# A change to a kernel

A Trainium2 kernel in raw Bass. Each change is traced through the code before it is run; then its result is given, and at the end why.

## The inputs

From the reference program:

~~~python
D_MODEL = 1024
BATCH = 1
SEQ = 512
DEPTH = 1
ATTN_WIDTH = D_MODEL // 2
ATTN_HEAD_DIM = 64
ATTN_QK_DIM = ATTN_HEAD_DIM // 2
ATTN_HEADS = ATTN_WIDTH // ATTN_HEAD_DIM
POOL_WIDTH = D_MODEL // 4
POOL_WINDOWS = (2, 4, 8, 16)
POOL_GROUPS = len(POOL_WINDOWS)
POOL_GROUP_DIM = POOL_WIDTH // POOL_GROUPS
CONV_WIDTH = D_MODEL // 4
CONV_GROUPS = 4
CONV_K = 3
MIX_WIDTH = ATTN_WIDTH + POOL_WIDTH + CONV_WIDTH
IN_WIDTH = 3 * ATTN_WIDTH + POOL_WIDTH + 3 * CONV_WIDTH
D_FF = ((8 * D_MODEL // 3 + 255) // 256) * 256
Q_BLOCK = 128
EPS = 1e-6
HEAD_DIM = 64
NA_HEADS = 8
NB_HEADS = 8
NB_KV_HEADS = 2
GRID_W = 64
NA_KH_MAX = 8
NA_KW = 16
WIN = 128
BLOCK = 128
ROPE_THETA = 10000.0
D_FF_2 = 2816
WIDTH_A = NA_HEADS * HEAD_DIM
WIDTH_BQ = NB_HEADS * HEAD_DIM
WIDTH_BKV = NB_KV_HEADS * HEAD_DIM
D_IN = 3 * WIDTH_A + WIDTH_BQ + 2 * WIDTH_BKV + 2 * D_MODEL
_drawn_inputs = setup_inputs
def setup_inputs(seed=0):
    out = dict(first_inputs(seed))
    for name, value in second_inputs(seed + 1).items():
        if name != "x":
            out[name + "_2"] = value
    return out
def setup_inputs(seed=0):
    import zlib
    import numpy as np
    out = dict(_drawn_inputs(seed))
    spreads = {}
    factors = {'lambda_q1': 8.0,
     'lambda_k1': 8.0,
     'lambda_q2': 5.505,
     'lambda_k2': 8.0,
     'ffn1_norm_2': 6.576,
     'mix_norm_2': 8.0,
     'na_rpb_2': 8.0,
     'sink_logit_2': 8.0,
     'ffn2_norm_2': 19.583,
     'final_norm_2': 7.539}
    for name, (base, spread) in spreads.items():
        noise = np.random.default_rng([zlib.crc32(name.encode()), seed]).standard_normal(out[name].shape)
        drawn = base * np.exp(spread * noise) if base else spread * noise
        out[name] = __import__('jax').numpy.asarray(drawn.astype(out[name].dtype))
    for name, factor in factors.items():
        out[name] = (out[name] * factor).astype(out[name].dtype)
    return out
~~~

## The kernel

This version passes the check below. Parts that the changes do not touch are left out, as marked.

~~~python
from contextlib import ExitStack, contextmanager
import concourse.bass as bass
import numpy as np
from concourse import mybir
P = 128
T = 512
D = 1024
KD = D // P
TT = T // P
FF = 2816
KF = FF // P
HALF = KF // 2
H = 8
DQ1 = 32
DH = 64
# ... lines 16 to 25 left out
EPS = 1e-6
FAR = 1e30
PAD = GRID - NEAR_COLS
LAMBDA_INIT = 0.2
# ... lines 30 to 34 left out
VECTORS = [("b_ada", 48), ("c", 8), ("g_mix", 8), ("g_subln", 4), ("pool_scale", 2), ("conv_w", 6),
           ("g_ffn", 8), ("g_final", 8), ("ffn1_norm_2", 8), ("mix_norm_2", 8), ("ffn2_norm_2", 8),
           ("final_norm_2", 8)]
ROW_OF, _at = {}, 0
for _name, _rows in VECTORS:
    ROW_OF[_name] = _at
    _at += _rows
N_ROWS = _at
SH1, SC1, GT1, SH2, SC2, GT2 = (KD * j for j in range(6))
# ... lines 44 to 79 left out
def repeat(eng, times, slopes):
    before = [(c, c.n, s) for c, s in slopes]
    with eng.Fori(0, times) as i:
        for c, _, s in before:
            c.i, c.slope = i, s
        yield i
    for c, n, s in before:
        assert c.n - n == s, (c.n - n, s)
        c.n, c.i = n + s * times, None
def program(nc, ins, out):
    ctx = ExitStack()
    with ctx:
        def sem(name):
            return ctx.enter_context(nc.semaphore(name))
        BASE = 16512
        END = nc.sbuf_usable_end
# ... lines 96 to 104 left out
        def region(start, limit, items):
            at, got = start, []
            for name, shape, dt in items:
                size = int(np.prod(shape[1:])) * BYTES
                got.append(place(name, shape, dt, at))
                at += size + (-size % 32)
                assert at <= limit, (name, at, limit)
            return got, at
# ... lines 113 to 121 left out
        ident = place("ident", [P, P])
        turn_m = place("turn_m", [P, P])
        rows = place("rows", [P, P])
        vcol = place("vcol", [P, P])
        modc = place("modc", [P, N_MOD])
        scale1 = place("scale1", [P, KD])
        scale2 = place("scale2", [P, KD])
        gff = place("gff", [P, KD])
        cact = place("cact", [P, KD])
        small = place("small", [P, 32])
        rcol = place("rcol", [P, 16])
        lamrow = place("lamrow", [P, 200])
# ... lines 134 to 140 left out
        sub8 = place("sub8", [P, 4])
# ... lines 142 to 146 left out
        OVER = area["at"]
        BIG_SIZE = 2 * KF * T * BYTES
        BIG = END - BIG_SIZE
        BIG -= BIG % 32
        BIG_END = BIG + BIG_SIZE
        eps = small[:, 0:1]
        mean_d = small[:, 1:2]
        one_col = small[:, 2:3]
        neg_lam = small[:, 3:4]
        sink = small[:, 4:12]
        neg_sink = small[:, 14:22]
        mean_h = small[:, 12:14]
# ... lines 159 to 169 stand in the diff
            ("dist", [P, 2 * T - P], F32)])
        y_side = place("y_side", [P, 4, T], F32, at1)
        (wpool_bd,), _ = region(at1 + 4 * T * BYTES, BIG_END, [("wpool_bd", [P, 2, P], F32)])
        (pool_u, pool_s, pool_d, conv_c, conv_u), _ = region(OVER, BIG, [
# ... lines 174 to 176 left out
        count_sb = rs_half[:, :], rs_fin[:, :]
# ... lines 178 to 183 left out
        (qa, ka, vp, vb, qb, near, rel, wt2, za, p2), _ = region(BIG2, END, [
            ("qa", [P, 4, T], F32), ("ka", [P, 4, T], F32), ("vp", [P, 7, T], F32), ("vb", [P, TT, P], F32),
            ("qb", [P, 4, T], F32), ("near", [P, 2, 2, 3, ROWS * 2 * COLS], F32), ("rel", [P, 2, ROWS * SPAN], F32),
            ("wt2", [P, 2, 10, P], F32), ("za", [P, KD, T], F32), ("p2", [P, 2, 2, 3 * P], F32)])
# ... lines 188 to 194 left out
        (m_lo, t_sa, t_sb, t_m), _ = region(NEAR_AT, ZA_AT, [
            ("m_lo", [P, KD, T], F32R), *((n, [P, T], F32) for n in ("t_sa", "t_sb", "t_m"))])
        o_tok = place("o_tok", [P, TT, D], at=BIG)
        psum = ctx.enter_context(nc.psum_tensor("psum", [P, 8, T], F32))
# ... lines 199 to 202 left out
        S_V, S_Q0, S_MIX1 = 0, 4, 6
        S_OUT1 = 20
        S_GU = [28, 88, 198]
        S_DN = [72, 132, 242]
# ... lines 207 to 213 stand in the diff
            return HALF if any(a <= s < a + 2 * KD for a in S_DN) else KD
        def pieces_of(s):
# ... lines 216 to 222 left out
        rows_landed, x_landed, const_landed = sem("rows_landed"), sem("x_landed"), sem("const_landed")
        lam_landed, dist_landed, table_landed = sem("lam_landed"), sem("dist_landed"), sem("table_landed")
# ... lines 225 to 233 stand in the diff
        consts_set, lam_set = sem("consts_set"), sem("lam_set")
        lam_exp, lam_prod = sem("lam_exp"), sem("lam_prod")
        cact_set, x_rms, xn_set, mod_set, x_root = sem("cact_set"), sem("x_rms"), sem("xn_set"), sem("mod_set"), sem("x_root")
        h_high, h_whole, h_ready = sem("h_high"), sem("h_whole"), sem("h_ready")
        v_high = sem("v_high")
        least_set, expd, ratio_set, combined = sem("least_set"), sem("expd"), sem("ratio_set"), sem("combined")
        sub_added, sub_root = sem("sub_added"), sem("sub_root")
        pads_set, pooled, conved = sem("pads_set"), sem("pooled"), sem("conved")
        o_squared, sub_scaled, y_set = sem("o_squared"), sem("sub_scaled"), sem("y_set")
        squared, summed = sem("squared"), sem("summed")
        cols_set, scale_set, root2 = sem("cols_set"), sem("scale_set"), sem("root2")
        scaled_x = sem("scaled_x")
        gate_scaled, gate_act, hid_set, hid_high, hid_ready = (sem(n) for n in (
# ... lines 247 to 259 left out
        bank, before, full, free_at = {}, {}, {}, {}
        last_turn, n_full, n_free = {}, [0] * 8, [0] * 8
        def plan(name, b, complete=None, read=None):
            if complete is None:
                n_full[b] += 1
                complete = (filled[b], n_full[b])
            if read is None:
                n_free[b] += 1
                read = (emptied[b], n_free[b])
            bank[name], before[name], full[name], free_at[name] = b, last_turn.get(b), complete, read
            last_turn[b] = name
        def plan_slab(name, b, s, read=None):
            plan(name, b, (w_used, s + 1), read)
# ... lines 273 to 283 stand in the diff
        plan_slab(("slab", S_Q0), 7, S_Q0)
        plan_slab(("slab", S_Q0 + 1), 6, S_Q0 + 1)
# ... lines 286 to 351 left out
        for i in range(TT):
            if i == TT - 1:
                plan(("sum", "last"), 6)
            for half in range(2):
                plan(("fin", i, half), 2 * i + half)
        def along(value, n, i=None, step=1):
            v = value(n)
# ... lines 359 to 365 stand in the diff
        def unit2(u):
            windowed, c, i = u < UN2 // 2, u % (UN2 // 2) // 4, u % 4
            return windowed, c, i, list(range(max(0, i - 1), min(TT, i + 2)))
        def width2(u):
            windowed, _, _, kts = unit2(u)
# ... lines 371 to 373 left out
        def slots2(u):
            windowed, _, i, _ = unit2(u)
# ... lines 376 to 384 left out
        def wait_filled(eng, name, n=None, i=None, step=1):
            key = name if n is None else (*name, n)
            s_, v = full[key]
            if i is not None:
                v = along(lambda m: full[(*name, m)][1], n, i, step)
            eng.wait_ge(s_, v)
# ... lines 391 to 396 stand in the diff
            def bank_of(name):
                return bank[name]
            def take(name, n=None, i=None, step=1):
                key = name if n is None else (*name, n)
                if i is not None:
                    key = (*name, n)
                    assert before[key] == (*name, n - step)
                    pe.wait_ge(free_at[key][0], along(lambda m: free_at[(*name, m)][1], n - step, i, step))
                elif before[key] is not None:
                    pe.wait_ge(*free_at[before[key]])
                return bank[key]
# ... lines 408 to 415 left out
            def chunk(o, s, js, xs, ready=None, start=True, stop=True):
                last = None
                for n, (j, (b_hi, b_lo)) in enumerate(zip(js, xs)):
                    if ready is not None:
                        pe.wait_ge(ready[0], ready[1] + n + 1)
                    w = tile(s, j)
# ... lines 422 to 428 stand in the diff
            def turned(src, name):
                for k in range(KD):
                    b = take((name, k))
# ... lines 432 to 464 stand in the diff
                last.then_inc(filled[b], 1)
# ... lines 466 to 477 left out
            def whole(name, s, xs=hs, ready=None):
                await_slab(s)
                b = take(name)
# ... lines 481 to 488 stand in the diff
                    await_slab(s)
                    take(("slab", s))
                b = bank_of(("slab", s))
# ... lines 492 to 494 left out
            for t in range(UN1 + 1):
                if t < UN1:
                    c, i = t // 4, t % 4
                    if i == 0:
                        for n, kind in enumerate("qk"):
                            wait_emptied(pe, ("slab", S_MIX1 + KINDS1.index((kind, c)) if c else S_Q0 + n))
# ... lines 501 to 605 left out
            def ffn(f, between):
                s0 = S_GU[f]
                h0 = 8 * GEN[f"ffn{f}"]
                def pair(n, i=None):
                    for key, sl in (("gate", 0), ("up", 1)):
                        await_slab(s0 + 2 * n + sl, i, 2)
                        b = take((key, f), n, i)
                        chunk(psum[:, b, :], s0 + sl, range(KD), hs, (h_ready, h0)).then_inc(w_used, 1)
                        if n == 0 and sl == 0:
                            between()
                def down_pair(n0, i=None):
                    for n in (n0, n0 + 1):
                        for half in range(2):
# ... lines 619 to 621 left out
                            ks = range(HALF * half, HALF * half + HALF)
# ... lines 623 to 670 left out
            for i in range(TT):
                for k in range(KD):
                    w = tile(s, k)
                    last = three(psum[:, b, P * i:P * i + P], h_hi[:, k, P * i:P * i + P], h_lo[:, k, P * i:P * i + P],
# ... lines 675 to 680 stand in the diff
            whole("kb", S_PROJ2 + 5)
            for c in range(4):
                whole(("qb", c), S_QB + c)
# ... lines 684 to 765 left out
            for i in range(TT):
                if i == TT - 1:
                    token_sums("last", "down2")
                for half in range(2):
                    b = take(("fin", i, half))
                    for k in range(4):
                        kk = 4 * half + k
                        pe.wait_ge(o_final, kk + 1)
                        last = pe.transpose(psum[:, b, P * k:P * k + P], o_scaled[:, kk, P * i:P * i + P], ident[:, :])
                    last.then_inc(filled[b], 1)
        @block.sync
# ... lines 777 to 787 stand in the diff
            def raw(s, j0=0, j1=KD, n=P):
                return w_raw[:, s % 2, j0 * P:j1 * P].rearrange("p (k n) -> p k n", n=n)
            def load(s, src, j0=0, j1=KD, n=P):
                sp.dma_start(raw(s, j0, j1, n), src).then_inc(raw_landed[s % 2], 16)
            w1 = ins["w_in"][0].rearrange("(k p) n -> p k n", p=P)
# ... lines 793 to 804 stand in the diff
                    for n in range(2):
                        free(s0 + n, i, 2)
                        load(s0 + n, src[:, :, bass.ds(i * 2 * P + P * n, P)])
# ... lines 808 to 853 left out
            for i in range(TT):
                for side in tok_set:
                    sp.wait_ge(side, i + 1)
                sp.dma_start(out[0, P * i:P * i + P, :], o_tok[:, i, :]).then_inc(out_landed, 16)
# ... lines 858 to 874 stand in the diff
                    act.wait_ge(w_used, s - 1 if i is None else i * step + s - 1)
                n = tiles_of(s) * P
                act.activation(w_hi[:, s % 2, 0:n], w_raw[:, s % 2, 0:n], ACT.Identity).then_inc(w_high, 1)
# ... lines 878 to 883 stand in the diff
                    act.wait_ge(x_rms, i)
                act.activation(junk[:, :], x_tok[:, i, :], ACT.Square, accum_out=rcol[:, i:i + 1]).then_inc(x_rms, 1)
# ... lines 886 to 909 stand in the diff
                b = wait_filled(act, ("v1", i))
                act.activation(v1[:, i, :], psum[:, b, :], ACT.Copy).then_inc(emptied[b], 1)
            def keep_q1(name, c):
                b = wait_filled(act, name)
                act.activation(q1[:, c, :], psum[:, b, :], ACT.Copy, scale=qscale[:, c:c + 1]).then_inc(emptied[b], 1)
            def keep_k1(name, c):
                b = wait_filled(act, name)
                act.activation(k1[:, c, :], psum[:, b, :], ACT.Copy).then_inc(emptied[b], 1)
# ... lines 918 to 1008 left out
            def out_chunks(phase, s0, col=None):
                def pair(n0, i=None, split_already=None):
                    for n in (n0, n0 + 1):
                        wait_summed(phase, n, i)
                        if n != split_already:
                            split_high(s0 + n + 1, i, 2)
                        wait_new(phase, n, i, 2)
                        if col is not None:
                            next_h(n, i, 2, col_of(col, n, i, 2))
                        square(n, i)
# ... lines 1019 to 1032 left out
            def ffn(f, between, down, last=False):
                s0 = S_GU[f]
                def pair(n, i=None):
                    if f or n:
                        split_high(s0 + 2 * n + 1, i, 2)
                    if n == 0:
                        between()
                    if f == 0:
                        b = wait_filled(act, ("gate", f), n, i)
                        act.activation(t_silu[:, :], psum[:, b, :], ACT.Silu).then_inc(gate_act, 1)
                    else:
                        v = KF * (f - 1) + n + 1
                        act.wait_ge(gate_scaled, v if i is None else i + v)
                        act.activation(t_silu[:, :], t_gate[:, :], ACT.Silu).then_inc(gate_act, 1)
                    split_high(s0 + 2 * n + 2, i, 2)
                    v = KF * f + n + 1
                    act.wait_ge(hid_set, v if i is None else i + v)
                    act.activation(hid_hi[:, slot_of(n, i), :], t_hid[:, :], ACT.Identity).then_inc(hid_high, 1)
# ... lines 1051 to 1155 left out
        def _(dve):
            steps = Count()
            def done(ins_):
# ... lines 1159 to 1165 stand in the diff
                dve.memset(at, value).then_inc(consts_set, 1)
            b = wait_filled(dve, "vectors")
            dve.tensor_copy(vcol[:, 0:N_ROWS], psum[:, b, 0:N_ROWS]).then_inc(emptied[b], 1)
# ... lines 1169 to 1205 stand in the diff
                   .then_inc(emptied[b], 1)
                wait_emptied(dve, ("mod", j))
            def mod_scale(dst, at, g):
                dve.scalar_tensor_tensor(out=dst[:, :], in0=modc[:, at:at + KD], scalar=1.0,
# ... lines 1210 to 1215 stand in the diff
                dve.tensor_tensor(w_lo[:, s % 2, 0:n], w_raw[:, s % 2, 0:n], w_hi[:, s % 2, 0:n].bitcast(F32),
                                  ALU.subtract).then_inc(w_ready, 1)
            def low(dst, whole_, high, n, i=None, step=1):
                dve.wait_ge(h_high, n + 1 if i is None else i * step + n + 1)
                dve.tensor_tensor(dst, whole_, high.bitcast(F32), ALU.subtract).then_inc(h_ready, 1)
            dve.wait_ge(mod_set, 1)
            for k in range(KD):
                m = k % 2
                wait_emptied(dve, ("xn", k))
# ... lines 1225 to 1237 stand in the diff
                c, i = u // 4, u % 4
                at = 8 * i + 2 * c
                dve.wait_ge(expd, 4 * u + 4)
                done(dve.reciprocal(quad[:, u % 2, 8:10], lsum[:, 1, at:at + 2]))
# ... lines 1242 to 1244 left out
                for j in range(2):
                    dve.scalar_tensor_tensor(out=p1[:, u % 2, j, 0, :], in0=p1[:, u % 2, j, 1, :],
                                             scalar=quad[:, u % 2, 10 + j:11 + j], in1=p1[:, u % 2, j, 0, :],
                                             op0=ALU.mult, op1=ALU.add).then_inc(combined, 1)
# ... lines 1249 to 1253 left out
            for t in range(UN1 + 2):
                if 1 <= t <= N_MIX1:
                    kind, c = KINDS1[t - 1]
                    name = ("slab", S_MIX1 + t - 1)
                    if kind == "xc":
                        wait_emptied(dve, ("slab", S_MIX1 + KINDS1.index(("cg", c))))
                        dve.wait_ge(pads_set, 1)
                        b = wait_filled(dve, name)
                        dve.tensor_tensor(conv_u[:, c, 1:T + 1], psum[:, b, :], conv_c[:, c, :], ALU.mult)\
                           .then_inc(emptied[b], 1)
                    elif kind == "bg":
                        dve.wait_ge(conved, c + 1)
                        b = wait_filled(dve, name)
                        dve.tensor_tensor(y_side[:, 2 + c, :], psum[:, b, :], conv_c[:, c, :], ALU.mult)\
# ... lines 1268 to 1273 stand in the diff
                        if t >= 2:
                            wait_filled(dve, ("t1", t - 2, j))
                        for m in range(2):
                            b = wait_filled(dve, ("s1", t, j, m))
                            dve.tensor_tensor_reduce(p1[:, t % 2, j, m, :], psum[:, b, :],
                                                     dist[:, T - P - P * i:2 * T - P - P * i], 1.0, 3e38,
                                                     ALU.add, ALU.min, quad[:, t % 2, 2 * j + m:2 * j + m + 1])\
                               .then_inc(emptied[b], 1)
                            if j == 1 and m == 0:
                                least(t, 0)
# ... lines 1284 to 1293 stand in the diff
            dve.scalar_tensor_tensor(out=el[:, :], in0=lsum[:, 0, :], scalar=EPS, in1=lsum[:, 0, :],
                                     op0=ALU.mult, op1=ALU.mult).then_inc(sub_added, 1)
            split_low(S_OUT1 + 1)
            dve.wait_ge(sub_added, 1)
            b = wait_filled(dve, "sub_sum")
            dve.tensor_tensor(rsub[:, :], psum[:, b, 0:32], el[:, :], ALU.add).then_inc(emptied[b], 1)
# ... lines 1300 to 1360 left out
            def ffn(f, between, before_down, down, last=False):
                s0 = S_GU[f]
                def pair(n, i=None):
                    if f or n:
                        split_low(s0 + 2 * n + 1, i, 2)
                    if n == 0:
                        between()
                    if f:
                        b = wait_filled(dve, ("gate", f), n, i)
                        dve.tensor_tensor(t_gate[:, :], psum[:, b, :], rs[:, :], ALU.mult).then_inc(gate_scaled, 1)
                    split_low(s0 + 2 * n + 2, i, 2)
                    v = KF * f + n + 1
                    dve.wait_ge(gate_act, v if i is None else i + v)
                    b = wait_filled(dve, ("up", f), n, i)
                    dve.tensor_tensor(t_hid[:, :], psum[:, b, :], t_silu[:, :], ALU.mult).then_inc(hid_set, 1)
                    dve.wait_ge(hid_set, v if i is None else i + v)
                    dve.wait_ge(hid_high, v if i is None else i + v)
                    at = slot_of(n, i)
# ... lines 1379 to 1386 stand in the diff
                    for n in (n0, n0 + 1):
                        s = S_DN[f] + 2 * n
                        split_low(s + 1, i, 4)
# ... lines 1390 to 1424 left out
                done(dve.scalar_tensor_tensor(out=x[:, at, :], in0=x[:, at, :], scalar=col_of("g_final", n, i, 2),
                                              in1=rs_fin[:, :], op0=ALU.mult, op1=ALU.mult))
# ... lines 1427 to 1556 left out
        def _(pool):
            steps = Count()
            def done(ins_):
# ... lines 1560 to 1589 stand in the diff
            for g in range(4):
                r = DH * (g % 2)
                pool.dma_start(wpool_bd[r:r + DH, g // 2, r:r + DH], ins["w_pool"][0, g]).then_inc(wpool_landed, 16)
# ... lines 1593 to 1601 stand in the diff
                done(pool.tensor_tensor(dst[:, lo:hi], src[:, lo - left:hi - left], src[:, lo + right:hi + right], ALU.add))
            for c, dst in enumerate((pool_d, pool_t)):
                wait_emptied(pool, ("slab", S_MIX1 + KINDS1.index(("u", c))))
# ... lines 1605 to 1610 left out
                for half in range(2):
                    r = slice(DH * half, DH * half + DH)
# ... lines 1613 to 1621 stand in the diff
                taps = [vcol[:, w0 + 2 * j + c:w0 + 2 * j + c + 1].to_broadcast([P, T]) for j in range(3)]
                done(pool.tensor_tensor(conv_c[:, c, :], conv_u[:, c, 0:T], taps[0], ALU.mult))
# ... lines 1624 to 1630 left out
            def sums(phase, clear, kinds=1):
# ... lines 1632 to 1637 left out
                with repeat(pool, KD // 2, []) as i:
                    for n in range(2):
                        for m in range(kinds):
                            v = SQUARES[phase] + kinds * n + m + 1
                            pool.wait_ge(squared, i * 2 * kinds + v)
                            pool.tensor_tensor(acc[:, m, :], acc[:, m, :], sq[:, n, m, :], ALU.add).then_inc(summed, 1)
                            pool.wait_ge(summed, i * 2 * kinds + v + SUM0)
            wait_filled(pool, ("mod", SC2 // KD))
            pool.memset(acc[:, 0, :], 0.0).then_inc(summed, SUM0)
            pool.wait_ge(summed, SUM0)
            for n in range(KD - 1):
# ... lines 1649 to 1657 stand in the diff
            for r in range(ROWS):
# ... lines 1659 to 1663 left out
            pool.wait_ge(hid_ready, 2 * KF)
            for dst, name in ((sin_sb[:, :], "k_sin"), (band[:, :], "k_band"), (near_mask[:, :, :], "k_near")):
                pool.dma_start(dst, ins[name]).then_inc(table_landed, 16)
# ... lines 1667 to 1700 left out
def kernel(**inputs):
# ... lines 1702 to 1715 left out
    ins = {k[3:]: nc.dram_tensor(k, v.shape, mybir.dt.from_np(v.dtype), kind="ExternalInput").ap()
# ... lines 1717 to 1721 left out
~~~

## The check

Each version is built for the chip and then run in the instruction-level simulator with its race detector on. The run must end, and the outputs must be finite and agree with the reference within bounds. A version can fail by a data race, a semaphore race, a deadlock, NaN or inf, wrong values, a read of memory that it has not written, or a refusal by the build. The simulator fills memory that was never written with NaN and refuses most reads of bytes that still belong to an earlier tile.

## Change 1, to the kernel above

~~~diff
--- before.py
+++ after.py
@@ -159,11 +159,11 @@
         (hid_hi, hid_lo), _ = region(BIG, BIG_END, [("hid_hi", [P, KF, T], F32R), ("hid_lo", [P, KF, T], F32R)])
         (t_gate, t_silu, t_hid), _ = region(OVER, BIG, [(n, [P, T], F32) for n in ("t_gate", "t_silu", "t_hid")])
         (x_scaled,), _ = region(OVER + 3 * T * BYTES, BIG, [("x_scaled", [P, 4, T], F32)])
-        (xn_t, ada_w), _ = region(BIG, BIG_END, [("xn_t", [P, KD, T], F32), ("ada_w", [P, 4, KD * T], F32)])
+        (xn_t, ada_w), _ = region(BIG, BIG_END, [("xn_t", [P, KD, T], F32), ("ada_w", [P, KD, 4 * T], F32)])
         ada_row = sq[:, :, :, :].rearrange("p a b t -> p a (b t)")
         mod_acc = acc[:, :, :].rearrange("p a t -> p (a t)")
-        (junk, hm, mod_row, first_acc), _ = region(OVER, BIG, [
-            ("junk", [P, D], F32), ("hm", [P, 2, T], F32), ("mod_row", [1, D], F32), ("first_acc", [P, D], F32)])
+        (junk, hm, mod_rows, cact_wide), _ = region(OVER, BIG, [
+            ("junk", [P, D], F32), ("hm", [P, 2, T], F32), ("mod_rows", [P, T], F32), ("cact_wide", [P, KD, DQ1], F32)])
         (q1, k1, v1, wt, o1, p1, dist), at1 = region(BIG, BIG_END, [
             ("q1", [P, 4, T], F32), ("k1", [P, 4, T], F32), ("v1", [P, TT, T], F32),
             ("wt", [P, 2, TT, 2, 2 * P], F32), ("o1", [P, 4, T], F32), ("p1", [P, 2, 2, 2, T], F32),
@@ -207,7 +207,8 @@
         S_PROJ2, S_QB, S_MIX2 = 148, 154, 158
         S_MERGE, S_OUT2 = 174, 190
         N_SLABS = 258
-        MOD_STEP = {5: SH2 // KD, 11: SC2 // KD}
+        MOD_STEP = {7: SH2 // KD, 15: SC2 // KD}
+        MOD_ORDER = [GT1 // KD, SH2 // KD, SC2 // KD, GT2 // KD]
         UN1, UN2 = 16, 32
         N_MIX1 = S_OUT1 - S_MIX1
         def tiles_of(s):
@@ -225,9 +226,9 @@
         rpb_copied = sem("rpb_copied")
         wpool_landed, count_landed, out_landed = sem("wpool_landed"), sem("count_landed"), sem("out_landed")
         raw_landed = [sem("raw_landed0"), sem("raw_landed1")]
-        ada_landed = [sem(f"ada_landed{j}") for j in range(4)]
+        ada_landed = [sem(f"ada_landed{k}") for k in range(KD)]
         row_landed = [sem("row_landed0"), sem("row_landed1")]
-        mod_summed, scale_summed = sem("mod_summed"), sem("scale_summed")
+        mod_added = sem("mod_added")
         w_high, w_ready, w_used = sem("w_high"), sem("w_ready"), sem("w_used")
         filled = [sem(f"bank_filled{b}") for b in range(8)]
         emptied = [sem(f"bank_emptied{b}") for b in range(8)]
@@ -273,11 +274,10 @@
         plan("vectors", 7)
         for k in range(KD):
             plan(("x", k), k % 4)
-        plan(("shift", 0), 4)
+        plan("first_rows", 7)
         for k in range(KD):
             plan(("xn", k), 4 + k % 3)
-        plan(("shift", 1), 5)
-        plan(("mod", 0), 7)
+        plan(("mod", 0), 5)
         for i in range(TT):
             plan_slab(("v1", i), i, S_V + 3)
         plan(("mod", GT1 // KD), 4)
@@ -359,7 +359,7 @@
             return v if i is None else i * (value(n + step) - v) + v
         def slot_of(n, i=None, step=1):
             return bass.ds(n if i is None else i * step + n, 1)
-        N_CONSTS = 15
+        N_CONSTS = 16
         YS = [6, 7, 4, 5, 0, 1, 2, 3]
         KINDS1 = [("q", 1), ("k", 1), ("cg", 0), ("u", 0), ("u", 1), ("q", 2), ("k", 2), ("cg", 1),
                   ("q", 3), ("k", 3), ("xc", 0), ("xc", 1), ("bg", 0), ("bg", 1)]
@@ -391,6 +391,16 @@
             return bank[key]
         def wait_emptied(eng, name):
             eng.wait_ge(*free_at[name])
+        def step_of(r):
+            return max(0, r - KD - 1) if r < 2 * KD else max(KD, r - KD - 1)
+        def step_slab(r):
+            return 2 + r // 2 if r < KD else S_MIX1 + min(step_of(r), N_MIX1 - 2) + 1
+        def row_slab(r):
+            return step_slab(r - 2) + 2 if r >= 2 else 1
+        def mod_row(eng, r):
+            j, k = MOD_ORDER[r // KD], r % KD
+            eng.dma_start(ada_row[:, r % 2, :], ins["w_ada"][0, P * k:P * k + P, D * j:D * j + D])\
+               .then_inc(row_landed[r % 2], 16)
         block = ctx.enter_context(nc.Block())
         @block.tensor
         def _(pe):
@@ -422,7 +432,7 @@
                     last = three(o, *w, b_hi, b_lo, start and n == 0, stop and n == len(js) - 1)
                 return last
             hs = [(h_hi[:, k, :], h_lo[:, k, :]) for k in range(KD)]
-            pe.wait_ge(const_landed, 32)
+            pe.wait_ge(const_landed, 16)
             pe.wait_ge(rows_landed, 16 * len(VECTORS))
             pe.transpose(psum[:, 7, 0:N_ROWS], rows[0:N_ROWS, :], ident[0:N_ROWS, 0:N_ROWS]).then_inc(filled[7], 1)
             pe.wait_ge(x_landed, 16 * TT)
@@ -432,33 +442,30 @@
                     for i in range(TT):
                         last = pe.transpose(psum[:, b, P * i:P * i + P], src[:, i, P * k:P * k + P], ident[:, :])
                     last.then_inc(filled[b], 1)
-            def shift_rows(j):
-                pe.wait_ge(ada_landed[j], 16)
-                b = take(("shift", j))
-                for k in range(KD):
-                    last = pe.matmul(psum[0:1, b, :], cact[:, k:k + 1], ada_w[:, j, T * k:T * k + T],
-                                     start=k == 0, stop=k == KD - 1)
-                last.then_inc(filled[b], 1)
+            def first_rows(ks):
+                for k in ks:
+                    pe.wait_ge(ada_landed[k], 16)
+                    b = take("first_rows") if k == 0 else bank_of("first_rows")
+                    for g in range(4):
+                        last = pe.matmul(psum[DQ1 * g:DQ1 * g + DQ1, b, :], cact_wide[:, k, :],
+                                         ada_w[:, k, T * g:T * g + T], start=k == 0, stop=k == KD - 1)
+                if k == KD - 1:
+                    last.then_inc(filled[b], 1)
             turned(x_tok, "x")
-            pe.wait_ge(cact_set, 1)
-            shift_rows(0)
+            pe.wait_ge(cact_set, 2)
+            first_rows(range(0, 4))
             pe.wait_ge(xn_set, TT)
             turned(xn_tok, "xn")
-            shift_rows(1)
-            pe.wait_ge(consts_set, N_CONSTS)
+            first_rows(range(4, KD))
+            wait_emptied(pe, "first_rows")
             b = take(("mod", 0))
-            for j in range(2):
-                wait_emptied(pe, ("shift", j))
-            for n in range(KD):
-                pe.matmul(psum[:, b, n:n + 1], mod_row[0:1, P * n:P * n + P], one_col[0:1, :], start=True, stop=True)
-            pe.wait_ge(scale_summed, 2)
-            for n in range(KD):
-                last = pe.matmul(psum[:, b, KD + n:KD + n + 1], first_acc[:, P * n:P * n + P], one_col,
+            for n in range(4):
+                last = pe.matmul(psum[:, b, n:2 * KD:4], mod_rows[:, P * n:P * n + P], ident[:, 0:P:DQ1],
                                  start=True, stop=True)
             last.then_inc(filled[b], 1)
             def mod_columns(j):
                 pe.wait_ge(consts_set, N_CONSTS)
-                pe.wait_ge(mod_summed, j - 1)
+                pe.wait_ge(mod_added, KD * (MOD_ORDER.index(j) + 1))
                 b = take(("mod", j))
                 for n in range(KD):
                     last = pe.matmul(psum[:, b, n:n + 1], mod_acc[:, P * n:P * n + P], one_col, start=True, stop=True)
@@ -481,8 +488,8 @@
                 last = chunk(psum[:, b, :], s, range(KD), xs, ready)
                 last.then_inc(w_used, 1)
             whole(("slab", S_Q0), S_Q0)
+            whole(("slab", S_Q0 + 1), S_Q0 + 1)
             mod_columns(GT1 // KD)
-            whole(("slab", S_Q0 + 1), S_Q0 + 1)
             def part(s, q, parts):
                 n = KD // parts
                 if q == 0:
@@ -675,6 +682,7 @@
                                  *w, k == 0, k == KD - 1)
             last.then_inc(w_used, 1)
             def rope_turn(name, src, n):
+                pe.wait_ge(const_landed, 32)
                 pe.wait_ge(roped, n)
                 b = take(name)
                 pe.matmul(psum[:, b, :], turn_m[:, :], src, start=True, stop=True).then_inc(filled[b], 1)
@@ -777,11 +785,8 @@
         def _(sp):
             for i in range(TT):
                 sp.dma_start(x_tok[:, i, :], ins["x"][0, P * i:P * i + P, :]).then_inc(x_landed, 16)
-            ada = ins["w_ada"][0].rearrange("(k p) n -> p k n", p=P)
-            sp.wait_ge(rows_landed, 16 * len(VECTORS))
-            for j in (0, 2, 1, 3):
-                sp.dma_start(ada_w[:, j, :].rearrange("p (k n) -> p k n", k=KD), ada[:, :, T * j:T * j + T])\
-                  .then_inc(ada_landed[j], 16)
+            for k in range(KD):
+                sp.dma_start(ada_w[:, k, :], ins["w_ada"][0, P * k:P * k + P, 0:4 * T]).then_inc(ada_landed[k], 16)
             def free(s, i=None, step=1):
                 if s >= 2:
                     sp.wait_ge(w_ready, s - 1 if i is None else i * step + s - 1)
@@ -793,12 +798,20 @@
             AW, PW = 4 * P, 2 * P
             o_k, o_v, o_p, o_b, o_c, o_x = AW, 2 * AW, 3 * AW, 3 * AW + PW, 3 * AW + 2 * PW, 3 * AW + 3 * PW
             first = {"q": 0, "k": o_k, "u": o_p, "cg": o_c, "xc": o_x, "bg": o_b}
+            def mod_rows_after(s):
+                for r in range(3 * KD):
+                    if max(row_slab(r), 1) == s:
+                        if r >= 2:
+                            sp.wait_ge(mod_added, r - 1)
+                        mod_row(sp, r)
             for s in range(4):
                 free(s)
                 load(s, w1[:, 2 * s:2 * s + 2, o_v:o_v + T], n=T)
+                mod_rows_after(s)
             for n, (kind, c) in enumerate([("q", 0), ("k", 0), *KINDS1]):
                 free(S_Q0 + n)
                 load(S_Q0 + n, w1[:, :, first[kind] + P * c:first[kind] + P * c + P])
+                mod_rows_after(S_Q0 + n)
             def columns(s0, w):
                 src = w.rearrange("(k p) n -> p k n", p=P)
                 with repeat(sp, KD // 2, []) as i:
@@ -858,17 +871,14 @@
             sp.wait_ge(out_landed, 16 * TT)
         @block.scalar
         def _(act):
+            act.dma_start(ident[:, :], ins["k_ident"]).then_inc(const_landed, 16)
             for name, n in VECTORS:
                 r = ROW_OF[name]
                 act.dma_start(rows[r:r + n, :], ins[name]).then_inc(rows_landed, 16)
-            act.dma_start(ident[:, :], ins["k_ident"]).then_inc(const_landed, 16)
-            act.dma_start(turn_m[:, :], ins["k_turn"]).then_inc(const_landed, 16)
             for n, name in enumerate(("lambda_q1", "lambda_q2", "lambda_k1", "lambda_k2")):
                 act.dma_start(lamrow[:, DQ1 * n:DQ1 * n + DQ1], ins[name].to_broadcast([P, DQ1]))\
                    .then_inc(lam_landed, 16)
             act.dma_start(sink, ins["sink_logit_2"].to_broadcast([P, H])).then_inc(lam_landed, 16)
-            for c in range(2):
-                act.dma_start(count_sb[c], ins["k_count"][:, c, :]).then_inc(count_landed, 16)
             def split_high(s, i=None, step=1):
                 act.wait_ge(raw_landed[s % 2], along(lambda m: landed_at[m], s, i, step))
                 if s >= 2:
@@ -878,6 +888,8 @@
             wait_emptied(act, "vectors")
             c0 = ROW_OF["c"]
             act.activation(cact[:, :], vcol[:, c0:c0 + KD], ACT.Silu).then_inc(cact_set, 1)
+            act.wait_ge(consts_set, 1)
+            act.activation(cact_wide[:, :, 0:1], vcol[:, c0:c0 + KD].unsqueeze(2), ACT.Silu).then_inc(cact_set, 1)
             act.wait_ge(x_landed, 16 * TT)
             for i in range(TT):
                 if i:
@@ -886,24 +898,22 @@
             act.wait_ge(x_rms, TT)
             act.wait_ge(consts_set, N_CONSTS)
             act.activation(rcol[:, 4:8], rcol[:, 0:4], ACT.Sqrt, bias=eps, scale=1.0 / D).then_inc(x_root, 1)
-            def keep_shift(j):
-                b = wait_filled(act, ("shift", j))
-                act.activation(mod_row[0:1, T * j:T * j + T], psum[0:1, b, :], ACT.Identity).then_inc(emptied[b], 1)
-            keep_shift(0)
             for k in range(KD):
                 b = wait_filled(act, ("xn", k))
                 act.activation(xn_t[:, k, :], psum[:, b, :], ACT.Identity).then_inc(emptied[b], 1)
             act.wait_ge(lam_prod, 1)
             act.activation(lamrow[:, 194:196], lamrow[:, 192:194], ACT.Exp).then_inc(lam_exp, 1)
-            keep_shift(1)
+            split_high(0)
+            split_high(1)
             act.wait_ge(mod_set, 1)
-            act.dma_start(dist[:, :], ins["k_dist"]).then_inc(dist_landed, 16)
             for k in range(KD):
                 wait_emptied(act, ("xn", k))
                 act.activation(h_hi[:, k, :], xn_t[:, k, :], ACT.Identity, bias=modc[:, SH1 + k:SH1 + k + 1],
                                scale=scale1[:, k:k + 1]).then_inc(h_high, 1)
-                if k in (0, 2):
-                    split_high(k // 2)
+            act.dma_start(dist[:, :], ins["k_dist"]).then_inc(dist_landed, 16)
+            act.dma_start(turn_m[:, :], ins["k_turn"]).then_inc(const_landed, 16)
+            for c in range(2):
+                act.dma_start(count_sb[c], ins["k_count"][:, c, :]).then_inc(count_landed, 16)
             for s in range(2, 5):
                 split_high(s)
             for i in range(TT):
@@ -1159,7 +1169,7 @@
                 ins_.then_inc(dve_step, 1)
                 steps.n += 1
                 dve.wait_ge(dve_step, steps.now())
-            for at, value in ((eps, EPS), (mean_d, 1.0 / D), (one_col, 1.0), (small[0:DH, 12:13], 1.0 / DH),
+            for at, value in ((cact_wide[:, :, :], 0.0), (eps, EPS), (mean_d, 1.0 / D), (one_col, 1.0), (small[0:DH, 12:13], 1.0 / DH),
                               (small[DH:P, 12:13], 0.0), (small[0:DH, 13:14], 0.0), (small[DH:P, 13:14], 1.0 / DH),
                               *((qscale[DH * (h % 2):DH * (h % 2) + DH, h // 2:h // 2 + 1],
                                  -float(DQ1) ** -0.5 * 2.0 ** (h + 1)) for h in range(H))):
@@ -1169,37 +1179,25 @@
             for k in range(KD):
                 b = wait_filled(dve, ("x", k))
                 dve.tensor_copy(x[:, k, :], psum[:, b, :]).then_inc(emptied[b], 1)
-            dve.wait_ge(cact_set, 1)
             wait_emptied(dve, "vectors")
             dve.wait_ge(x_root, 1)
             done(dve.reciprocal(rcol[:, 8:12], rcol[:, 4:8]))
             for i in range(TT):
                 dve.tensor_scalar(xn_tok[:, i, :], x_tok[:, i, :], rcol[:, 8 + i:9 + i], None, ALU.mult).then_inc(xn_set, 1)
-            def lambda_and_gains():
-                dve.wait_ge(lam_landed, 80)
-                done(dve.tensor_tensor(lamrow[:, 128:192], lamrow[:, 0:64], lamrow[:, 64:128], ALU.mult))
-                dve.tensor_reduce(lamrow[:, 192:194], lamrow[:, 128:192].rearrange("p (a d) -> p a d", a=2),
-                                  mybir.AxisListType.X, ALU.add).then_inc(lam_prod, 1)
-                dve.tensor_scalar(neg_sink, sink, -1.0, None, ALU.mult).then_inc(lam_set, 1)
-                dve.wait_ge(lam_exp, 1)
-                dve.scalar_tensor_tensor(out=neg_lam, in0=lamrow[:, 195:196], scalar=-LAMBDA_INIT, in1=lamrow[:, 194:195],
-                                         op0=ALU.add, op1=ALU.subtract).then_inc(lam_set, 1)
-                s0 = ROW_OF["g_subln"]
-                dve.tensor_scalar(sub8[:, :], vcol[:, s0:s0 + 4], 1.0 - LAMBDA_INIT, None, ALU.mult).then_inc(lam_set, 1)
-                g0, f0 = ROW_OF["g_final"], ROW_OF["ffn1_norm_2"]
-                dve.tensor_tensor(gff[:, :], vcol[:, g0:g0 + KD], vcol[:, f0:f0 + KD], ALU.mult).then_inc(lam_set, 1)
-            for j in range(2):
-                dve.wait_ge(ada_landed[2 + j], 16)
-                at = first_acc[:, T * j:T * j + T]
-                done(dve.tensor_scalar(at, ada_w[:, 2 + j, 0:T], cact[:, 0:1], None, ALU.mult))
-                for k in range(1, KD):
-                    last = dve.scalar_tensor_tensor(out=at, in0=ada_w[:, 2 + j, T * k:T * k + T], scalar=cact[:, k:k + 1],
-                                                    in1=at, op0=ALU.mult, op1=ALU.add)
-                    if k < KD - 1:
-                        done(last)
-                last.then_inc(scale_summed, 1)
-                if j == 0:
-                    lambda_and_gains()
+            dve.wait_ge(lam_landed, 80)
+            done(dve.tensor_tensor(lamrow[:, 128:192], lamrow[:, 0:64], lamrow[:, 64:128], ALU.mult))
+            dve.tensor_reduce(lamrow[:, 192:194], lamrow[:, 128:192].rearrange("p (a d) -> p a d", a=2),
+                              mybir.AxisListType.X, ALU.add).then_inc(lam_prod, 1)
+            dve.tensor_scalar(neg_sink, sink, -1.0, None, ALU.mult).then_inc(lam_set, 1)
+            dve.wait_ge(lam_exp, 1)
+            dve.scalar_tensor_tensor(out=neg_lam, in0=lamrow[:, 195:196], scalar=-LAMBDA_INIT, in1=lamrow[:, 194:195],
+                                     op0=ALU.add, op1=ALU.subtract).then_inc(lam_set, 1)
+            s0 = ROW_OF["g_subln"]
+            dve.tensor_scalar(sub8[:, :], vcol[:, s0:s0 + 4], 1.0 - LAMBDA_INIT, None, ALU.mult).then_inc(lam_set, 1)
+            g0, f0 = ROW_OF["g_final"], ROW_OF["ffn1_norm_2"]
+            dve.tensor_tensor(gff[:, :], vcol[:, g0:g0 + KD], vcol[:, f0:f0 + KD], ALU.mult).then_inc(lam_set, 1)
+            b = wait_filled(dve, "first_rows")
+            dve.tensor_copy(mod_rows[:, :], psum[:, b, :]).then_inc(emptied[b], 1)
             def mod_group(j, n):
                 b = wait_filled(dve, ("mod", j))
                 dve.tensor_tensor(modc[:, KD * j:KD * j + n], psum[:, b, 0:n], vcol[:, KD * j:KD * j + n], ALU.add)\
@@ -1210,6 +1208,15 @@
                                          in1=vcol[:, ROW_OF[g]:ROW_OF[g] + KD], op0=ALU.add, op1=ALU.mult).then_inc(mod_set, 1)
             mod_group(0, 2 * KD)
             mod_scale(scale1, SC1, "g_mix")
+            def mod_step(r):
+                k, row = r % KD, ada_row[:, r % 2, :]
+                dve.wait_ge(row_landed[r % 2], 16 * (r // 2 + 1))
+                if k == 0:
+                    dve.tensor_scalar(mod_acc, row, cact[:, 0:1], None, ALU.mult).then_inc(mod_added, 1)
+                else:
+                    dve.wait_ge(mod_added, r)
+                    dve.scalar_tensor_tensor(out=mod_acc, in0=row, scalar=cact[:, k:k + 1], in1=mod_acc, op0=ALU.mult,
+                                             op1=ALU.add).then_inc(mod_added, 1)
             def split_low(s, i=None, step=1):
                 dve.wait_ge(w_high, s + 1 if i is None else i * step + s + 1)
                 n = tiles_of(s) * P
@@ -1225,13 +1232,14 @@
                 done(dve.tensor_scalar(hm[:, m, :], xn_t[:, k, :], scale1[:, k:k + 1], modc[:, SH1 + k:SH1 + k + 1],
                                        ALU.mult, ALU.add))
                 low(h_lo[:, k, :], hm[:, m, :], h_hi[:, k, :], k)
-                if k in (0, 2):
-                    split_low(k // 2)
-            for s in range(2, 5):
+                if k in (0, 1):
+                    split_low(k)
+            for s in range(2, 6):
                 split_low(s)
-            split_low(5)
+                for r in range(2 * (s - 2), 2 * (s - 2) + 2):
+                    mod_step(r)
+            split_low(6)
             mod_group(GT1 // KD, KD)
-            split_low(6)
             dve.wait_ge(dist_landed, 16)
             dve.wait_ge(lam_set, 4)
             def combine(u):
@@ -1268,6 +1276,10 @@
                            .then_inc(emptied[b], 1)
                 if 1 <= t <= UN1:
                     combine(t - 1)
+                if t - 1 in MOD_STEP:
+                    mod_group(MOD_STEP[t - 1], KD)
+                if t - 1 in MOD_STEP and MOD_STEP[t - 1] == SC2 // KD:
+                    mod_scale(scale2, SC2, "g_ffn")
                 if t < UN1:
                     i = t % 4
                     for j in range(2):
@@ -1284,10 +1296,9 @@
                     least(t, 1)
                 if t < N_MIX1:
                     split_low(S_MIX1 + t + 1)
-                if t - 1 in MOD_STEP:
-                    mod_group(MOD_STEP[t - 1], KD)
-                if t - 1 in MOD_STEP and MOD_STEP[t - 1] == SC2 // KD:
-                    mod_scale(scale2, SC2, "g_ffn")
+                for r in range(KD, 3 * KD):
+                    if step_of(r) == t:
+                        mod_step(r)
                 if t in (UN1, UN1 + 1):
                     for n, c in enumerate((2, 3) if t == UN1 else (0, 1)):
                         low(h_lo[:, 4 + c, :], y_side[:, c, :], h_hi[:, 4 + c, :], (8 if t == UN1 else 10) + n)
@@ -1379,8 +1390,15 @@
                     dve.tensor_tensor(hid_lo[:, at, :], t_hid[:, :], hid_hi[:, at, :].bitcast(F32), ALU.subtract)\
                        .then_inc(hid_ready, 1)
                 pair(0)
-                with repeat(dve, KF - 2, []) as i:
-                    pair(1, i)
+                if f == 0:
+                    for k in range(KD):
+                        pair(1 + k)
+                        mod_step(3 * KD + k)
+                    with repeat(dve, KF - 2 - KD, []) as i:
+                        pair(1 + KD, i)
+                else:
+                    with repeat(dve, KF - 2, []) as i:
+                        pair(1, i)
                 pair(KF - 1)
                 before_down()
                 def down_pair(n0, i=None):
@@ -1560,30 +1578,6 @@
                 ins_.then_inc(pool_step, 1)
                 steps.n += 1
                 pool.wait_ge(pool_step, steps.now())
-            rows_loaded = [0, 0]
-            def mod_row(j, k):
-                pool.dma_start(ada_row[:, k % 2, :], ins["w_ada"][0, P * k:P * k + P, D * j:D * j + D])\
-                    .then_inc(row_landed[k % 2], 16)
-            def mod_products(j, loaded=1):
-                for k in range(KD):
-                    if loaded <= k + 1 < KD:
-                        mod_row(j, k + 1)
-                    rows_loaded[k % 2] += 16
-                    pool.wait_ge(row_landed[k % 2], rows_loaded[k % 2])
-                    if k == 0:
-                        done(pool.tensor_tensor(mod_acc, ada_row[:, 0, :], cact[:, 0:1].to_broadcast([P, D]), ALU.mult))
-                    else:
-                        done(pool.tensor_tensor(ada_row[:, k % 2, :], ada_row[:, k % 2, :],
-                                                cact[:, k:k + 1].to_broadcast([P, D]), ALU.mult))
-                        last = pool.tensor_tensor(mod_acc, mod_acc, ada_row[:, k % 2, :], ALU.add)
-                        if k + 1 < KD:
-                            done(last)
-                last.then_inc(mod_summed, 1)
-                pool.wait_ge(mod_summed, j - 1)
-            for k in range(2):
-                mod_row(GT1 // KD, k)
-            pool.wait_ge(cact_set, 1)
-            mod_products(GT1 // KD, 2)
             pool.dma_start(rpb_rows, ins["rpb"].unsqueeze(0).to_broadcast([COLS + 1, n_rpb])).then_inc(rpb_copied, 16)
             pool.wait_ge(h_ready, KD)
             done(pool.memset(wpool_bd[:, :, :], 0.0))
@@ -1593,9 +1587,6 @@
             done(pool.memset(pool_u[:, :], 0.0))
             done(pool.memset(conv_u[:, :, :], 0.0))
             pool.memset(pool_s[:, :, 0:1], 0.0).then_inc(pads_set, 1)
-            mod_row(SH2 // KD, 0)
-            wait_filled(pool, ("mod", GT1 // KD))
-            mod_products(SH2 // KD)
             pool.wait_ge(count_landed, 32)
             def window_sum(dst, src, reach, lo, hi):
                 left, right = (1, 0) if reach == 0 else (reach, reach)
@@ -1613,9 +1604,6 @@
                     done(pool.tensor_tensor(dst[r, :], pool_s[r, half, 8:8 + T], count_sb[c][r, :], ALU.mult))
                 pool.tensor_tensor(dst[:, :], dst[:, :], pool_u[:, 8:8 + T], ALU.subtract).then_inc(pooled, 1)
                 pool.wait_ge(pooled, c + 1)
-            mod_row(SC2 // KD, 0)
-            wait_filled(pool, ("mod", SH2 // KD))
-            mod_products(SC2 // KD)
             w0 = ROW_OF["conv_w"]
             for c in range(2):
                 wait_emptied(pool, ("slab", S_MIX1 + KINDS1.index(("xc", c))))
@@ -1649,9 +1637,10 @@
                 pool.wait_ge(squared, n + 1)
                 pool.tensor_tensor(acc[:, 0, :], acc[:, 0, :], sq[:, n % 2, 0, :], ALU.add).then_inc(summed, 1)
                 pool.wait_ge(summed, SUM0 + n + 1)
-            pool.wait_ge(hid_ready, 2)
-            mod_row(GT2 // KD, 0)
-            mod_products(GT2 // KD)
+            wait_filled(pool, ("sum", "ffn0"))
+            for r in range(3 * KD, 4 * KD):
+                pool.wait_ge(mod_added, r - 1)
+                mod_row(pool, r)
             wait_filled(pool, ("mod", GT2 // KD))
             sums("down0", None, 2)
             pool.wait_ge(rpb_copied, 16)
~~~

### Trace

1. Hunks in order.
- `ada_w` becomes [P, 8, 2048], and `mod_rows` and `cact_wide` replace `mod_row` and `first_acc`.
- `MOD_STEP` becomes {7, 15}, and `MOD_ORDER` is new.
- `ada_landed` has 8 semaphores, and `mod_added` replaces two sums.
- PSUM plan: `first_rows` in bank 7, `("mod", 0)` in bank 5. `N_CONSTS` is 16.
- New helpers `step_of`, `step_slab`, `row_slab` and `mod_row`.
- PE: `first_rows`, new column matmuls, `mod_columns` waits on `mod_added`, and slab 5 goes ahead of it. `rope_turn` waits for `const_landed` 32.
- SP: eight `ada_w` loads, and `mod_rows_after(s)` after each early slab load.
- ACT: DMAs reordered, `cact_wide` written, `keep_shift` gone, splits 0 and 1 moved.
- DVE: a memset added, `first_acc` gone, `mod_step` in the prologue, the unit loop and ffn0.
- Pool: `mod_products` gone; rows 24 to 31 issued before GT2.

2. Space and layout. `ada_w` keeps 65536 bytes per partition. The OVER region was 4096 × 4 = 16384 bytes and is now 4096 + 4096 + 2048 + 1024 = 11264, so it shrinks.

3. Are the first modulation values right? `first_rows` writes `psum[DQ1 * g:DQ1 * g + DQ1, b, :]` for g = 0..3, start partitions 0, 32, 64 and 96, each with M = 32 and N = 512. `start` is set at k = 0 for each g. On the Trainium skill's PSUM page a first matmul clears the bits of the written quadrants only, so four groups in four quadrants of one bank stand apart. Row 32g holds columns 512g..512g+511. The later matmul multiplies `mod_rows[:, P * n:P * n + P]` by `ident[:, 0:P:DQ1]`, four columns selecting rows 0, 32, 64 and 96, into `n:2 * KD:4`. Column 4g+n then holds outputs 512g+128n, the order that `mod_group(0, 2 * KD)` wants. The values are right.

4. Who writes `cact_wide`? The first constant is `(cact_wide[:, :, :], 0.0)`, and ACT waits for `consts_set` 1 before writing column 0. PE waits for `cact_set` 2. The constant list has 1 + 7 + 8 = 16 entries, equal to `N_CONSTS`. Every byte that the matmul reads is written.

5. Is `cact` still ordered for DVE after its `wait_ge(cact_set, 1)` went? DVE waits on `first_rows` filled before any `mod_step`, and PE filled it only after `cact_set` 2. That chain closes it.

6. Does `const_landed` stay unambiguous? `ident` alone brings 16. `turn_m` is issued by ACT after `mod_set` 1, which depends on PE having passed the wait for 16. The two cannot mix.

7. Banks. `("xn", k)` uses 4 + k % 3, so bank 5 ends with k = 7, and `take(("mod", 0))` waits for its release. Bank 7 goes vectors, `first_rows`, slab 4. PE waits for `first_rows` emptied before reading `mod_rows`. No collision shows.

8. Row streaming, first trips. SP rows 0 and 1 follow slab 1. `row_slab(2)` = `step_slab(0) + 2` = 4, and row 2 waits for `mod_added` 1. DVE does steps 0 and 1 after `split_low(2)`, which needs only slab 2, so this advances. Rows 4, 5 follow slab 5; rows 6, 7 slab 6; rows 8, 9 slab 7. Row 9 waits for 8, given by `mod_step(7)` after `split_low(5)`. Slab 5 is already loaded, so no cycle arises there.

9. Are the waits on `row_landed` sound? Row r is issued after `mod_added` ≥ r-1, so step r-2 has consumed the same buffer and its semaphore stands at 16·(r//2). Only row r can bring the next 16. This is the one-transfer-in-flight pattern, and the shared buffer is also protected.

10. Middle rows. For r = 8..15, `step_of` is 0, 0, 1, 2, 3, 4, 5, 6. Row 10: `step_slab(8)` = 6 + 0 + 1 = 7, plus 2 gives 9; row 11 also 9; row 12 is 10; row 17 uses `step_of(15)` = 6, so 13 + 2 = 15. At t = 0 DVE runs `split_low(7)` and then steps 8 and 9, and slab 9 needs `w_ready` 8, which is available. GT1 was read by `mod_group` before step 8 overwrites `mod_acc`; step 15 is done at t = 6, ahead of SH2's group at t = 8.

11. Last rows. For r ≥ 16, `step_of` = max(8, r-9): 16 and 17 give 8, 18 gives 9, 19 gives 10, 20 gives 11, 21 gives 12, 22 gives 13, 23 gives 14. Then:
- `row_slab(18)` and `row_slab(19)` = 15 + 2 = 17.
- `row_slab(20)` = 16 + 2 = 18.
- `row_slab(21)` = `step_slab(19)` + 2 = (6 + 10 + 1) + 2 = 19.
- `row_slab(22)` = (6 + 11 + 1) + 2 = 20.
- `row_slab(23)` = (6 + min(12, 12) + 1) + 2 = 21.

12. Is `mod_rows_after` ever called with 20 or 21? Its calls are in `for s in range(4)` and in the loop over `[("q", 0), ("k", 0), *KINDS1]`. `KINDS1` has 14 entries, so that loop runs n = 0..15 and covers slabs 4..19. `columns` begins with `free` and `load` only. The helper is new, so a further call would have to be a `+` line, and there is none. Pool's loop issues `range(3 * KD, 4 * KD)`, rows 24..31. Rows 22 and 23 are issued by nobody.

13. Who needs them? DVE at t = 13 reaches `if step_of(r) == t: mod_step(r)` with r = 22. That waits for `row_landed[0]` ≥ 16 · 12 = 192. Even rows issued are 0, 2, …, 20: eleven rows, 176. Could Pool's row 24 supply the missing 16? Pool first waits for `("sum", "ffn0")` filled and then `mod_added` ≥ 23, while `mod_added` stands at 22. Both lie beyond DVE's stop. DVE therefore waits for ever.

14. The stop spreads: PE lacks the releases and products of later units, ACT lacks `w_ready` progress, SP stalls in `free`, and Pool stalls. No queue has an independent way to raise `row_landed[0]`.

15. Remaining places. In ffn0, `pair(1 + k)` for 8 plus a repeat of KF - 2 - 8 = 12 plus the two ends makes 22 pairs, as before. `dist` lies in bytes 64K to 67.5K of BIG, over `ada_w`, and its DMA follows `mod_set`, which follows the PE reads. The bytes behind `count_sb` rest on omitted lines and are not judged.

16. Weighing. The missing rows 22 and 23 stop DVE on every schedule, and no earlier race was found in the printed lines. The forecast is a hang at `mod_step(22)` in unit step 13.

Verdict before the run: it deadlocks (chance of passing: 4 in 100).

### Result

The version deadlocked.

~~~text
DeadlockException: Deadlock detected!
simulate(): machine quiescent with 9 timeline(s) still parked — deadlock:
  Core 0: PE waits for DVE, DVE waits for PL, PL waits for PE.
  The program has branches, so an instruction said to be still to come may never run.
  Core 0: PE is stuck at I-1194 (EventSemaphore, just before kernel.py:525): combined (Sem158) is 26 and must be >= 27. DVE I-7617 (TensorScalarPtr, kernel.py:1254) would add 1, but comes 6 instructions after I-7607, where DVE is stuck; 5 more instructions would add to it.
  Core 0: DVE is stuck at I-7607 (EventSemaphore, just before kernel.py:1218): row_landed0 (Sem120) is 176 and must be >= 192. PL I-9289 (DMACopy, kernel.py:402) would add 16, but comes 17 instructions after I-9263, where PL is stuck; 3 more instructions would add to it.
  Core 0: PL is stuck at I-9263 (EventSemaphore, just before kernel.py:1634): bank_filled6 (Sem132) is 9 and must be >= 11. PE I-1215 (Matmult, kernel.py:542) would add 1, but comes 18 instructions after I-1194, where PE is stuck; 20 more instructions would add to it.
  Core 0: SP is stuck at I-9528 (FusedRegOps, just before kernel.py:796): w_ready (Sem124) is 21 and must be >= 22. DVE I-7682 (TensorTensor, kernel.py:1223) would add 1, but comes 53 instructions after I-7607, where DVE is stuck; 92 more instructions would add to it.
  Core 0: ACT is stuck at I-5805 (Activation, kernel.py:943): least_set (Sem155) is 28 and must be >= 29. DVE I-7629 (TensorScalarPtr, ke
~~~

## Trying a fix

Step 12 found this fault. DVE's `row_landed0` at 176, needing 192, is the missing even row 22; row 23 is missing too. The repair must issue both at their planned slabs, 20 and 21. `columns` likely loads those, and there neither row delays its own slab.

~~~diff
--- before.py
+++ after.py
@@ -815,6 +815,11 @@
             def columns(s0, w):
                 src = w.rearrange("(k p) n -> p k n", p=P)
-                with repeat(sp, KD // 2, []) as i:
-                    for n in range(2):
+                head = 2 if s0 == S_OUT1 else 0
+                for n in range(head):
+                    free(s0 + n)
+                    load(s0 + n, src[:, :, P * n:P * n + P])
+                    mod_rows_after(s0 + n)
+                with repeat(sp, (KD - head) // 2, []) as i:
+                    for n in range(head, head + 2):
                         free(s0 + n, i, 2)
                         load(s0 + n, src[:, :, bass.ds(i * 2 * P + P * n, P)])
~~~

Row 22 follows slab 20 and waits for `mod_added` 21, given at t = 11; row 23 follows slab 21 and waits for 22, given at t = 12. Neither wait needs a later slab. Two plain loads and three turns of two keep eight. The risk lies in the unprinted call with `S_OUT1`, and in the later reuse of `sq` and the ffn0 rows, which the hang hid. The printed waits order these, so a pass is likelier than not. Chance of passing: 80 in 100.

The patched version stopped with an error in the simulator.

~~~text
RuntimeError: Attempt to update semaphore #120 row_landed0 in software dma but it must start at 0 and instead its value is 192
~~~

### A second try, on top of the first

The first fault is gone: the run no longer stops at `row_landed0` 176, and the slip that it hid now shows. The message says that semaphore 120, `row_landed0`, has 192 when a software DMA updates it, and must start at 0. SP issues even rows 0, 2, ..., 22, twelve of them, and 16 · 12 = 192. Row 24 is the next even row, and Pool issues it: `mod_row(pool, r)` is a software DMA, and the change's `mod_row` puts it on `row_landed[r % 2]`, which SP has filled. Odd row 25 repeats the slip on `row_landed1`. Rows 24 to 31 therefore need two semaphores of their own, counted from 0, and `mod_step` must wait on the same pair. Pool keeps issuing them, since SP's place by then lies in unprinted lines.

~~~diff
--- before.py
+++ after.py
@@ -229,4 +229,5 @@
         ada_landed = [sem(f"ada_landed{k}") for k in range(KD)]
         row_landed = [sem("row_landed0"), sem("row_landed1")]
+        late_landed = [sem("late_landed0"), sem("late_landed1")]
         mod_added = sem("mod_added")
         w_high, w_ready, w_used = sem("w_high"), sem("w_ready"), sem("w_used")
@@ -398,8 +399,12 @@
         def row_slab(r):
             return step_slab(r - 2) + 2 if r >= 2 else 1
+        def row_mark(r):
+            if r < 3 * KD:
+                return row_landed[r % 2], 16 * (r // 2 + 1)
+            return late_landed[r % 2], 16 * ((r - 3 * KD) // 2 + 1)
         def mod_row(eng, r):
             j, k = MOD_ORDER[r // KD], r % KD
             eng.dma_start(ada_row[:, r % 2, :], ins["w_ada"][0, P * k:P * k + P, D * j:D * j + D])\
-               .then_inc(row_landed[r % 2], 16)
+               .then_inc(row_mark(r)[0], 16)
         block = ctx.enter_context(nc.Block())
         @block.tensor
@@ -1216,5 +1221,5 @@
             def mod_step(r):
                 k, row = r % KD, ada_row[:, r % 2, :]
-                dve.wait_ge(row_landed[r % 2], 16 * (r // 2 + 1))
+                dve.wait_ge(*row_mark(r))
                 if k == 0:
                     dve.tensor_scalar(mod_acc, row, cact[:, 0:1], None, ALU.mult).then_inc(mod_added, 1)
~~~

Rows 24 and 25 now start their semaphores at 0, and each side climbs 16 to 64 over four rows. Row r still waits for `mod_added` of at least r - 1, so one transfer per semaphore is in flight and the buffer is free of row r - 2. Two more semaphores must fit in 256; the printed numbers reach 158, so they likely do. What remains is the unprinted place of the GT2 columns and the code after it. Chance of passing: 84 in 100.

The patched version passed the check.

The last run confirms that all 32 rows land and that Pool's rows may be issued once their semaphores stand at 0 at Pool's first use; the patched version was not run on a chip. Both patches together cure the faults and keep the streaming, though SP's first two `S_OUT1` loads leave the repeat. The first patch guessed that an unprinted `columns` call takes `S_OUT1`; its run bore that out, with twelve even rows counted.

## Why change 1 failed

The first rule is in the code: a wait needs increments that some instruction issues. Before the change Pool issued each group's rows itself, k = 0 to 7, in `mod_products` and in the `mod_row` calls ahead of it, and counted them in `rows_loaded`, so no row depended on a slab number. A chip would wait for ever as well, since the DMAs are absent from the program; not run there.

The second rule comes from the simulator: a semaphore must be 0 when a software DMA first uses it. The Trainium skill's page on DMA has a like rule, that a DMA's semaphore must be 0 at its first DMA use. SP's rows 0 and 1 met that, but the message shows that the simulator also asks it of Pool's first software DMA, even when every earlier transfer has ended. Before the change all rows went through Pool, so `row_landed` began at 0 for its only user. The change moved rows 0 to 23 to SP and left 24 to 31 with Pool on the same pair.

The trace in hindsight. Steps 11 to 13 decided it and hold; the slab numbers follow from the printed helpers. One reason in step 14 is false: it says that ACT lacks `w_ready` progress, but the message parks ACT on `least_set`, and the printed `split_high` waits for `raw_landed` and `w_used`. It is SP that is parked on `w_ready`. Pool was parked before the `("sum", "ffn0")` wait of step 13, likely at `wait_filled(pool, ("mod", SC2 // KD))`; the conclusion stands. Steps 9 and 13 looked only at the count on `row_landed`, and no step asked whether Pool's software DMA may follow SP's on one semaphore. That second fault lay behind the hang. The `count_sb` bytes of step 15 rest on left-out lines; the patched version passed, and no fault showed there.

To carry over. When a change issues DMAs by matching a computed slab index against the slabs a loop visits, evaluate the index for the last rows and check that each lies inside that range. Then compare the number of transfers issued with the highest value waited for. When it also splits the transfers between engines, check that a software DMA's semaphore is still 0 at its first use.
